# A change to a kernel

A Trainium2 kernel in raw Bass. Each change is traced through the code before it is run; then its result is given, and at the end why.

## The inputs

From the reference program:

~~~python
D_MODEL = 1024
BATCH = 1
SEQ = 256
DEPTH = 1
GRID_W = 64
CTX_LEN = 256
MIX_W = D_MODEL
F_GROUPS = 4
F_DIM = D_MODEL // 8
FOURIER_W = F_GROUPS * F_DIM
GDN_HEADS = 4
GDN_DK = D_MODEL // 8
GDN_DV = D_MODEL // 8
QK_W = GDN_HEADS * GDN_DK
V_W = GDN_HEADS * GDN_DV
IN_W = FOURIER_W + 2 * QK_W + 2 * V_W + 4 * GDN_HEADS
SHORT_CONV = 3
CHUNK = 64
D_FF = ((8 * D_MODEL // 3 + 127) // 128) * 128
EPS = 1e-6
DEPTH_2 = 2
N_MIXERS = 2
N_LAYERS_A = (DEPTH_2 + 1) // 2
N_LAYERS_B = DEPTH_2 // 2
PLE_DIM = 256
CONV_A_WIDTH = 3
D_RNN = D_MODEL
LRU_BLOCK = 256
N_LRU_BLOCKS = D_RNN // LRU_BLOCK
CONV_B_WIDTH = 4
RG_C = 8.0
N_GROUPS = 4
EXPERTS_PER_GROUP = 8
N_EXPERTS = N_GROUPS * EXPERTS_PER_GROUP
TOP_K = 2
D_EXPERT = 512
ROUTE_BLOCK = 128
_drawn_inputs = setup_inputs
def setup_inputs(seed=0):
    out = dict(first_inputs(seed))
    for name, value in second_inputs(seed + 1).items():
        if name != "x":
            out[name + "_2"] = value
    return out
def setup_inputs(seed=0):
    import zlib
    import numpy as np
    out = dict(_drawn_inputs(seed))
    spreads = {}
    factors = {'b_rgate_b_2': 59.177,
     'b_igate_b_2': 31.412,
     'b_router_group_2': 5.198,
     'b_router_expert_2': 4.119,
     'norm_ple_2': 3.757,
     'b_ple_gate_2': 31.043}
    for name, (base, spread) in spreads.items():
        noise = np.random.default_rng([zlib.crc32(name.encode()), seed]).standard_normal(out[name].shape)
        drawn = base * np.exp(spread * noise) if base else spread * noise
        out[name] = __import__('jax').numpy.asarray(drawn.astype(out[name].dtype))
    for name, factor in factors.items():
        out[name] = (out[name] * factor).astype(out[name].dtype)
    return out
~~~

## The kernel

This version passes the check below. Parts that the changes do not touch are left out, as marked.

~~~python
import math
import numpy as np
# ... lines 3 to 8 stand in the diff
ACT = mybir.ActivationFunctionType
AX = mybir.AxisListType.X
P = 128
D = 1024
KT = D // P
SEQ = 256
NH = SEQ // P
HEADS = 4
DFF = 2816
FT = DFF // P
# ... lines 19 to 25 left out
DE = 512
# ... lines 27 to 32 stand in the diff
LN_EXP, SILU, SIGMOID, GELU, EXP, SQRT = (
    f"{n}_and_others" for n in ("natural_log_exp", "silu", "sigmoid", "gelu_apprx_tanh", "exp", "sqrt"))
BANKS = 4
LOG1P = [1.0 / (2 * i + 1) for i in range(8)]
def layout(items):
    at, out = 0, {}
# ... lines 39 to 42 left out
PARAMS, PARAMS_N = layout([
# ... lines 44 to 49 left out
CONSTS, CONSTS_N = layout([
# ... lines 51 to 53 left out
FOURIER, FOURIER_N = layout([("cos_c", P), ("nsin_c", P), ("w_f", 4 * P), ("cos_l", 2 * SEQ), ("sin_l", 2 * SEQ)])
DENSE = [("ada0", 4, CHUNK), ("w_in", 5, CHUNK), ("fourier", 1, FOURIER_N), ("ada1", 4, CHUNK), ("ada2", 4, CHUNK), ("w_out", 2, CHUNK), ("w_up", 11, CHUNK),
# ... lines 56 to 61 stand in the diff
        ("out_b", 4), ("ple1", 8)]
def plan():
    first, n, use, at = {}, 0, {}, 0
    for name, count, _ in DENSE:
        first[name] = n
        n += 6 * PAIRS if name.startswith("moe") else count
    for name, count in USES:
        use[name] = at
        at += count
    free = {}
    for stage in ("ada0", "ada1", "ada2"):
        for c in range(4):
            free[first[stage] + c] = ("dense_full", use[stage] + max(1, 2 * c))
    for c, last in enumerate((4, 8, 10, 12, 14)):
        free[first["w_in"] + c] = ("dense_full", use["kv"] + last)
    free[first["fourier"]] = ("dense_full", use["dft_y"] + 2)
    for stage, users, per, n_chunks in (("w_out", "w_out", 2, 2), ("w_up", "up", 2, 11), ("w_in_a", "in_a", 2, 6),
# ... lines 79 to 86 stand in the diff
        free[first[f"ple{layer}"]] = ("dense_full", use[f"ple{layer}"] + 3)
        free[first[f"ple{layer}"] + 1] = ("dense_full", use[f"ple{layer}"] + 7)
        free[first[f"ple_w{layer}"]] = ("dense_full", use[f"ple{layer}"] + 8)
# ... lines 90 to 97 stand in the diff
])
SEMAPHORES = [
# ... lines 100 to 107 left out
    "tok_mm", "tok_sb", "tok_sb2", "mask_ready", "gates_ready", "lg_mm", "lg_sb", "lg_cols", "route_dve", "route_act", "rank_mm", "route_ready",
# ... lines 109 to 127 stand in the diff
        return params[:, at + a:at + (n if size is None else a + size)]
    def con(name):
        at, n = CONSTS[name]
        return consts[:, at:at + n]
    def wk(name, size=None, off=0):
        at, n = WORK[name]
        return work[:, at + off:at + off + (size or n)]
    def flat(at, n):
        assert at + n <= WORK_N
        return work[:, at:at + n]
# ... lines 138 to 142 left out
    ktok = wk("ktok").rearrange("p (u h d) -> p u h d", u=4, h=HEADS)
    vtok = wk("vtok").rearrange("p (u h d) -> p u h d", u=4, h=HEADS)
    ctxT = wk("ktok").rearrange("p (k t) -> p k t", k=KT)
    zs = wk("zs").rearrange("p (h t) -> p h t", h=HEADS)
    cat = wk("cat").rearrange("p (k t) -> p k t", k=KT)
    uT = wk("oT").rearrange("p (g t) -> p g t", g=4)
    state = wk("S").rearrange("p (d h e) -> p d h e", d=2, h=HEADS)
    oT = wk("oT").rearrange("p (h t) -> p h t", h=HEADS)
    neg = wk("masks", 2 * P).rearrange("p (d t) -> p d t", d=2)
    level = wk("masks", LEVELS * P, 2 * P).rearrange("p (l t) -> p l t", l=LEVELS)
    dtmp = wk("dtmp").rearrange("p (n d h t) -> p n d h t", n=4, d=2, h=HEADS)
# ... lines 154 to 159 left out
    sq2 = wk("dtmp").rearrange("p (k s t) -> p k s t", k=KT, s=2)
# ... lines 161 to 167 stand in the diff
    beta = wk("small", 32, 64).rearrange("p (u c) -> p u c", u=4)
# ... lines 169 to 175 left out
    yT = flat(0, 2048).rearrange("p (k t) -> p k t", k=KT)
    xnT, sq1 = xn[:, :, 0], xn[:, :, 1]
    prod = flat(2048, FT * SEQ).rearrange("p (f t) -> p f t", f=FT)
# ... lines 179 to 201 left out
    yg = flat(0, 2048).rearrange("p (k t) -> p k t", k=KT)
    uu = flat(2048, 2048).rearrange("p (k t) -> p k t", k=KT)
    rr, th, gi = ([flat(4096 + 2048 * (3 * d + i), 2048).rearrange("p (k t) -> p k t", k=KT) for d in range(2)]
                  for i in range(3))
# ... lines 206 to 215 stand in the diff
    block = ctx_block.__enter__()
# ... lines 217 to 226 stand in the diff
        for name, count, size in DENSE:
            base = FIRST[name]
# ... lines 229 to 234 left out
            gate, up = (t[w][layer].rearrange("e (p j) f -> e p (j f)", j=KT) for w in ("w_gate", "w_up"))
            down = t["w_down"][layer].rearrange("e (p j) f -> e p (j f)", j=4)
            chunks = (gate, gate, up, up, down, down)
            for c, w in enumerate(chunks):
# ... lines 239 to 245 stand in the diff
            sp.wait_ge(S["route_ready"], layer + 1)
            over = sp.value_load(flag[0:1, 0:1], min_val=0, max_val=1)
            with sp.If(over > 0):
                gate, up = (t[w][layer].rearrange("e (j p) f -> e p j f", p=P) for w in ("w_gate", "w_up"))
                down = t["w_down"][layer].rearrange("e (j p) f -> e p j f", p=P)
                with sp.Fori(0, E) as e:
                    sp.wait_ge(S[f"ov_down{layer}"], e * 2 + 1)
                    for c, (w, k) in enumerate(((gate, KT), (up, KT), (down, 4))):
                        sp.dma_start(ring[c][:].rearrange("p (j f) -> p j f", j=k), w[e]).then_inc(S[f"ov_full{layer}"], 16)
                sp.wait_ge(S[f"ov_down{layer}"], 2 * E + 1)
                sp.nop()
        sp.wait_ge(S["fin_ready"], 1)
        sp.dma_start(t["out"], yT).then_inc(S["out_store"], 16)
        sp.wait_ge(S["out_store"], 16)
    @block.tensor
    def _(pe):
        mm = nc.tensor.matmul
        count = {}
        def signal(ins, name):
            ins.then_inc(S[name], 1)
            count[name] = count.get(name, 0) + 1
            return count[name]
        def dense(n, tiles, ready=None):
            if n >= BANKS:
                released(pe, n - BANKS)
            for a, b, products in tiles:
                for k, (w, x) in enumerate(products):
                    if ready and a == 0:
# ... lines 274 to 287 stand in the diff
                    pe.wait_ge(S["sq_ready"], 4 * (count.get("norms", 0) + 1) + k // 2 + 1)
# ... lines 289 to 314 left out
        def ada_step(part, m):
            if m < 4:
                ada_rows(part, m)
            if m:
# ... lines 319 to 342 stand in the diff
        w_fourier = arrived(pe, FIRST["fourier"])
        def fo(name, a=0, n=None):
            at, size = FOURIER[name]
# ... lines 346 to 458 left out
                    signal(heads(a3, lambda h: kd[:, d, h], lambda h: vnew[:, d, h]), "ds_mm")
# ... lines 460 to 489 stand in the diff
                released(pe, moe.last_use[layer] - b)
# ... lines 491 to 520 left out
            def scatter(i):
# ... lines 522 to 524 left out
                for q in range(4):
                    if q in (0, 3):
                        pe.wait_ge(S["scat_add"], (i - 1) * 4 + (1 if q == 3 else 0) + layer * (4 * PAIRS + 5) + 1)
# ... lines 528 to 530 left out
                                  start=True, stop=True)
# ... lines 532 to 539 stand in the diff
            with pe.Fori(0, PAIRS) as i:
                pe.wait_ge(S["xg_act"], i + extra + 1)
                pe.wait_ge(S["xg_dve"], i + extra + 1)
                for c, b, sem in ((0, bank[0], "gate_mm"), (2, bank[1], "up_mm")):
# ... lines 544 to 548 left out
                    last.then_inc(S[sem], 1)
                pe.wait_ge(S["scat_add"], i * 4 + layer * (4 * PAIRS + 5) + 1)
# ... lines 551 to 598 left out
        def ple(layer):
# ... lines 600 to 608 stand in the diff
                    (SEQ * i, SEQ * i + SEQ, [(w[:, D * k + P * (2 * b + i):D * k + P * (2 * b + i) + P], pT[:, layer, k])
                                              for k in range(2)]) for i in range(2)])
        moe.last_use = [USE["out_a"] + 3, USE["out_b"] + 3]
# ... lines 612 to 618 stand in the diff
        for d in range(2):
            for j in range(KT):
                at = [((d * 4 + j // 2) * 2 + k) * 256 + P * (j % 2) for k in range(2)]
# ... lines 622 to 628 stand in the diff
    def bc(ap, shape):
        for _ in range(len(shape) - len(ap.shape)):
# ... lines 631 to 633 left out
    def _(act):
        count = {}
        def signal(ins, name):
            ins.then_inc(S[name], 1)
            count[name] = count.get(name, 0) + 1
            return count[name]
        def after(ins):
            act.wait_ge(S["act_step"], signal(ins, "act_step"))
        def free(ins, use):
            ins.then_inc(S[f"dense_free{use % BANKS}"], 1)
        def full(use):
            act.wait_ge(S["dense_full"], use + 1)
        def root(source, out, scale, sem, name):
            act.wait_ge(S[sem], count.get(sem + "s", 0) + 1)
            count[sem + "s"] = count.get(sem + "s", 0) + 1
            after(act.activation(out, source, ACT.Ln, bias=con("eps"), scale=scale))
            signal(act.activation(out, out, ACT.Exp, scale=-0.5), name)
        def squares(src, waits):
            functions(LN_EXP)
            for i, (sem, value) in enumerate(waits):
# ... lines 654 to 659 stand in the diff
        def functions(name):
# ... lines 661 to 663 left out
        act.dma_start(params[:], t["params"]).then_inc(S["param_load"], 16)
        act.dma_start(consts[:], t["consts"]).then_inc(S["const_load"], 16)
        act.wait_ge(S["param_load"], 16)
        act.wait_ge(S["zeroed"], 1)
# ... lines 668 to 673 stand in the diff
        for i in range(4):
            pair = slice(2 * i, 2 * i + 2)
# ... lines 676 to 689 stand in the diff
        functions(SILU)
        for i in range(8):
# ... lines 692 to 700 stand in the diff
        for b in range(2):
# ... lines 702 to 712 left out
        signal(act.activation(gtmp[1], gtmp[1], ACT.Exp, scale=-1.0), "ab_act")
# ... lines 714 to 739 left out
        for u in range(4):
# ... lines 741 to 746 stand in the diff
        for n in range(4):
# ... lines 748 to 758 left out
            for l in range(1, LEVELS):
                for d in range(2):
                    i = 2 * (LEVELS * n + l) + d
                    act.wait_ge(S["lvl_p"], i + 1)
                    signal(act.activation(pmat[:, d], by_head(banks[d][0]), ACT.Copy), "lvl_p_sb")
# ... lines 764 to 790 stand in the diff
            if j >= 2:
# ... lines 792 to 797 stand in the diff
# ... lines 798 to 811 left out
            with act.Fori(0, PAIRS) as i:
# ... lines 813 to 817 left out
                act.activation(hidT, bank[4][:], ACT.Copy).then_inc(S["ht_sb"], 1)
                act.wait_ge(S["down_mm"], i * 2 + 2 * done + 1)
                act.activation(ysb[:, 0:512], bank[6][:], ACT.Copy).then_inc(S["y_act"], 1)
                act.wait_ge(S["pwt_mm"], i + extra + 2)
                act.activation(pwt, bank[4][:, 0:SEQ], ACT.Copy).then_inc(S["pwt_sb"], 1)
            over = act.value_load(flag[0:1, 0:1], min_val=0, max_val=1)
            with act.If(over > 0):
                with act.Fori(0, E) as e:
                    for u in range(NH):
# ... lines 827 to 829 left out
# ... lines 830 to 836 stand in the diff
                full(n)
                for x in range(2):
                    j = 2 * b + x
# ... lines 840 to 855 stand in the diff
# ... lines 856 to 870 left out
# ... lines 871 to 882 stand in the diff
            return m.unsqueeze(1).to_broadcast(shape)
        for n in range(4):
# ... lines 885 to 889 left out
            for l in range(LEVELS):
                for d in range(2):
# ... lines 892 to 900 left out
                    if l == 1:
                        if n < 3:
                            pool.tensor_tensor(kd[:, d], ktok[:, u], bc(decayT[:, d, :, last], shape), ALU.mult)
                        if s:
# ... lines 905 to 910 stand in the diff
                pool.wait_ge(S["onehot"], i + extra + 1)
                pool.wait_ge(S["pwt_mm"], i + extra + 1)
# ... lines 913 to 918 stand in the diff
        count = {}
        def signal(ins, name):
            ins.then_inc(S[name], 1)
            count[name] = count.get(name, 0) + 1
            return count[name]
        def after(ins):
            dve.wait_ge(S["dve_step"], signal(ins, "dve_step"))
        def free(ins, use):
            ins.then_inc(S[f"dense_free{use % BANKS}"], 1)
        def full(use):
# ... lines 929 to 942 stand in the diff
                if k < KT:
                    signal(v.scalar_tensor_tensor(tmp[:, k % 4], yT[:, k], gain(k), rstd, ALU.mult, ALU.mult), "dve_step")
                if k:
                    dve.wait_ge(S["dve_step"], count["dve_step"] - (1 if k < KT else 0))
# ... lines 947 to 979 left out
# ... lines 980 to 986 stand in the diff
            signal(ins, "xn_scaled")
# ... lines 988 to 1035 left out
        shape = [P, HEADS, P]
# ... lines 1037 to 1039 left out
        for n in range(4):
# ... lines 1041 to 1054 left out
                signal(v.tensor_tensor(begc[:, d], beta[:, u, 4 * d:4 * d + 4], egcol[:, d], ALU.mult), "dve_step")
# ... lines 1056 to 1080 left out
            for d in range(2):
# ... lines 1082 to 1091 left out
                if n < 3:
                    dve.wait_ge(S["ds_mm"], e + 1)
                    if n == 0:
                        signal(v.tensor_copy(state[:, d], by_head(a3)), "s_ready")
# ... lines 1096 to 1110 stand in the diff
            free(v.tensor_tensor(prod[:, f], bank[n % BANKS][:, 0:SEQ], sgate[:, f % 2], ALU.mult), n)
        for f in range(FT):
# ... lines 1113 to 1116 left out
            for dy, dx in taps:
# ... lines 1118 to 1123 left out
                else:
# ... lines 1125 to 1132 stand in the diff
            x = full(n)
            dve.wait_ge(S["c_sb"], j + 1)
            ins = v.tensor_tensor(ch[:, j % 2], c_sb[:, j % 2], x[:, SEQ:2 * SEQ], ALU.mult)
# ... lines 1136 to 1138 left out
            if j % 2:
                n = USE["in_a"] + 3 * (j // 2) + 2
                x = full(n)
                for i in range(2):
# ... lines 1143 to 1148 stand in the diff
                x = full(n)
                pair = slice(2 * b, 2 * b + 2)
                free(v.tensor_tensor(hT[:, pair], hT[:, pair], x[:].rearrange("p (k t) -> p k t", k=2), ALU.add), n)
# ... lines 1152 to 1158 stand in the diff
            signal(v.memset(ysb[:, 0:512], 0.0), "y_act")
# ... lines 1160 to 1314 left out
        for d in range(2):
# ... lines 1316 to 1318 left out
            if d == 0:
# ... lines 1320 to 1326 stand in the diff
                       "dve_step")
# ... lines 1328 to 1335 stand in the diff
        roots()
# ... lines 1337 to 1360 left out
        size = 1 << l
# ... lines 1362 to 1376 left out
    w_in, conv = a["w_in"][0], a["w_qkv_conv"][0]
    both = np.stack([a["c"][0], a["c_ctx"]], 1)
# ... lines 1379 to 1393 left out
    params = np.concatenate([parts[n].reshape(P, -1) for n in PARAMS], 1)
    assert params.shape == (P, PARAMS_N) and consts.shape == (P, CONSTS_N) and masks.shape == (P, MASKS_N)
    dft["w_f"] = a["w_fourier"][0].transpose(1, 0, 2).reshape(P, -1)
    def chunks(w, width=512):
# ... lines 1398 to 1404 left out
    dense = ada[:4]
    dense += [c for n in (1024, 1536, 512, 2048, 0) for c in chunks(w_in[:, n:n + 512])]
    dense += [np.concatenate([dft[n] for n in FOURIER], 1)] + ada[4:]
    dense += chunks(a["w_out"][0]) + chunks(tile_order(a["w_up"][0], up_order)) + chunks(a["w_down"][0], P)
# ... lines 1409 to 1428 left out
~~~

## The check

Each version is built for the chip and then run in the instruction-level simulator with its race detector on. The run must end, and the outputs must be finite and agree with the reference within bounds. A version can fail by a data race, a semaphore race, a deadlock, NaN or inf, wrong values, a read of memory that it has not written, or a refusal by the build. The simulator fills memory that was never written with NaN and refuses most reads of bytes that still belong to an earlier tile.

## Change 1, to the kernel above

~~~diff
--- before.py
+++ after.py
@@ -3,6 +3,7 @@
 import concourse.bass as bass
 from concourse import mybir
 F32 = mybir.dt.float32
+F32R = mybir.dt.float32r
 I32 = mybir.dt.int32
 U32 = mybir.dt.uint32
 ALU = mybir.AluOpType
@@ -27,6 +28,7 @@
 SLOTS = 64
 PAIRS = E // 2
 RING = 6
+LOAD_SLOTS = 4
 CHUNK = 4096
 LEVELS = 7
 NEG = -1e30
@@ -56,6 +58,7 @@
          ("w_down", 8, FT * P), ("w_in_a", 6, CHUNK), ("w_out_a", 2, CHUNK), ("moe0", 0, 0), ("ple0", 2, CHUNK),
          ("ple_w0", 1, 2 * D), ("w_in_b", 4, CHUNK), ("gates", 2, CHUNK), ("w_out_b", 2, CHUNK), ("moe1", 0, 0),
          ("ple1", 2, CHUNK), ("ple_w1", 1, 2 * D)]
+SPLIT = ("w_in", "w_out", "w_up", "w_down", "w_in_a", "w_out_a", "ple0", "w_in_b", "w_out_b", "ple1")
 USES = [("ada0", 8), ("kv", 8), ("q", 2), ("z", 2), ("u", 2), ("dft_w", 2), ("vtok", 4), ("dft_b", 4),
         ("ada1", 8), ("dft_y", 2), ("ada2", 8), ("ktok", 4),
         ("w_out", 4), ("up", FT), ("down", 4), ("in_a", 12), ("out_a", 4), ("ple0", 8), ("in_b", 8), ("gates", 16),
@@ -79,8 +82,9 @@
                                         ("w_out_a", "out_a", 2, 2), ("w_in_b", "in_b", 2, 4), ("w_out_b", "out_b", 2, 2)):
         for c in range(n_chunks):
             free[first[stage] + c] = ("dense_full", use[users] + per * (c + 1))
-    for c in range(8):
-        free[first["w_down"] + c] = ("dense_full", use["down"] + c // 2 + 1)
+    for c in range(4):
+        free[first["w_down"] + 2 * c] = ("down_half", c + 1)
+        free[first["w_down"] + 2 * c + 1] = ("dense_full", use["down"] + c + 1)
     for c in range(2):
         free[first["gates"] + c] = ("dense_full", use["gates"] + 16)
     for layer in range(2):
@@ -90,8 +94,28 @@
         for c, (sem, per) in enumerate((("gate_mm", 1), ("gate_mm", 1), ("up_mm", 1), ("up_mm", 1), ("down_mm", 2), ("down_mm", 2))):
             for i in range(PAIRS):
                 free[first[f"moe{layer}"] + 6 * i + c] = (sem, per * (layer * PAIRS + i + 1))
-    return first, use, free
-FIRST, USE, FREE = plan()
+    slot, arrival, load_after, splits, high_slot, high_after = {}, {}, {}, [], {}, {}
+    loads, until, turn = [0] * RING, {}, 0
+    for name, count, _ in DENSE:
+        moe = name.startswith("moe")
+        for c in range(6 if moe else count):
+            n = first[name] + c
+            if moe:
+                r = c
+            elif name == "fourier":
+                r = RING - 1
+            else:
+                r, turn = turn % LOAD_SLOTS, turn + 1
+            slot[n], arrival[n], load_after[n] = r, 16 * (loads[r] + 1), until.get(r)
+            loads[r] += PAIRS if moe else 1
+            until[r] = free[n + 6 * (PAIRS - 1)] if moe else free[n]
+            if name in SPLIT:
+                r = LOAD_SLOTS + len(splits) % 2
+                high_slot[n], high_after[n] = r, until.get(r)
+                until[r] = free[n]
+                splits.append(n)
+    return first, use, free, slot, arrival, load_after, splits, high_slot, high_after
+FIRST, USE, FREE, SLOT, ARRIVAL, LOAD_AFTER, SPLITS, HIGH_SLOT, HIGH_AFTER = plan()
 WORK, WORK_N = layout([
     ("kc", 2048), ("vc", 2048), ("qc", 1024), ("ktok", 2048), ("vtok", 2048), ("zs", 1024), ("cat", 2048),
     ("S", 1024), ("oT", 1024), ("masks", MASKS_N), ("dtmp", 4096), ("small", 328),
@@ -109,19 +133,29 @@
     "onehot", "onehot_w", "gather_mm", "xg_act", "xg_dve", "gate_mm", "up_mm", "sg_sb", "hh_sb", "t_mm", "ht_sb",
     "down_mm", "y_act", "y_dve", "pwt_mm", "pwt_sb", "scat_mm", "scat_add", "moe_done",
     "lru_log", "lru_exp", "lru_var", "lru_sqrt", "lru_h", "fin_ready",
+    "down_half", "w_high", "w_low", "x_high", "prod_ready", "y_ready", "cat_gated", "lru_mul",
 ] + [f"slot_full{r}" for r in range(RING)] + [f"dense_free{b}" for b in range(BANKS)] \
   + [f"ov_{what}{layer}" for layer in range(2) for what in ("full", "gu", "sg", "hh", "t", "ht", "down", "add")]
 def build(nc, t):
     S = {name: nc.alloc_semaphore(name) for name in SEMAPHORES}
-    ring = [nc.alloc_sbuf_tensor(f"ring{r}", [P, CHUNK], F32) for r in range(RING)]
+    rounded = {}
+    def both_ways(name, shape):
+        tensor = nc.alloc_sbuf_tensor(name, shape, F32)
+        at = nc.sbuf_base - 4 * int(np.prod(shape[1:]))
+        rounded[tensor.name] = nc.alloc_sbuf_tensor_at(f"{name}_rounded", shape, F32R, offset=at)
+        return tensor
+    def rv(ap):
+        return bass.AP(rounded[ap.tensor.name], ap.offset, ap.ap)
+    ring = [both_ways(f"ring{r}", [P, CHUNK]) for r in range(RING)]
     bank = [nc.alloc_psum_tensor(f"bank{b}", [P, 512], F32) for b in range(8)]
     hT = nc.alloc_sbuf_tensor("hT", [P, KT, SEQ], F32)
-    xn = nc.alloc_sbuf_tensor("xn", [P, KT, 2, SEQ], F32)
-    params = nc.alloc_sbuf_tensor("params", [P, PARAMS_N], F32)
+    xn = both_ways("xn", [P, KT, 2, SEQ])
+    params = both_ways("params", [P, PARAMS_N])
     consts = nc.alloc_sbuf_tensor("consts", [P, CONSTS_N], F32)
-    work = nc.alloc_sbuf_tensor("work", [P, WORK_N], F32)
+    work = both_ways("work", [P, WORK_N])
     mod = nc.alloc_sbuf_tensor("mod", [P, 48, 2], F32)
     gains = nc.alloc_sbuf_tensor("gains", [P, 5, KT], F32)
+    w_abh = both_ways("w_abh", [P, KT * 16])
     flag = nc.alloc_sbuf_tensor("flag", [P, 1], I32)
     def par(name, a=0, size=None):
         at, n = PARAMS[name]
@@ -161,7 +195,7 @@
     sqk = wk("dtmp", 1024, 3072).rearrange("p (n t) -> p n t", n=2)
     ada_row = wk("cat", 1024, 1024).rearrange("p (m n) -> p m n", m=2)
     c_cols = wk("S", KT * 32).rearrange("p (k m) -> p k m", k=KT)
-    ab_rows = wk("dtmp", 512)
+    ab_rows = wk("S", 512, 512)
     fo_w = wk("dtmp", 1024).rearrange("p (x n) -> p x n", x=2)
     fo_b = wk("dtmp", 2048, 1024).rearrange("p (x u g e) -> p x u g e", x=2, u=2, g=4)
     ab = wk("small", 64, 0).rearrange("p (u c) -> p u c", u=4)
@@ -206,10 +240,18 @@
     a_sq = [xn[:, :, d] for d in range(2)]
     nls = flat(17408, 16)
     nlt = [flat(17424 + 16 * i, 16) for i in range(5)]
+    xh2 = wk("dtmp").rearrange("p (k s t) -> p k s t", k=KT, s=2)
+    cath = wk("ktok").rearrange("p (k t) -> p k t", k=KT)
+    prodh = flat(10240, FT * SEQ).rearrange("p (f t) -> p f t", f=FT)
+    yh = flat(4096, 2048).rearrange("p (k t) -> p k t", k=KT)
+    xh = sq1
     pT = flat(16384, 1024).rearrange("p (l k t) -> p l k t", l=2, k=2)
     def arrived(eng, n):
-        eng.wait_ge(S[f"slot_full{n % RING}"], 16 * (n // RING + 1))
-        return ring[n % RING]
+        eng.wait_ge(S[f"slot_full{SLOT[n]}"], ARRIVAL[n])
+        return ring[SLOT[n]]
+    def parts_of(n):
+        size = FT * P if FIRST["w_down"] <= n < FIRST["w_down"] + 8 else CHUNK
+        return (0, size // 2), (size // 2, size)
     def released(eng, n):
         eng.wait_ge(S[f"dense_free{n % BANKS}"], n // BANKS + 1)
     ctx_block = nc.Block()
@@ -217,10 +259,10 @@
     @block.sync
     def _(sp):
         def load(n, src, size):
-            if n >= RING:
-                sem, value = FREE[n - RING]
+            if LOAD_AFTER[n]:
+                sem, value = LOAD_AFTER[n]
                 sp.wait_ge(S[sem], value)
-            sp.dma_start(ring[n % RING][:, 0:size], src).then_inc(S[f"slot_full{n % RING}"], 16)
+            sp.dma_start(ring[SLOT[n]][:, 0:size], src).then_inc(S[f"slot_full{SLOT[n]}"], 16)
         sp.dma_start(ctxT, t["ctx"]).then_inc(S["ctx_load"], 16)
         sp.dma_start(hT[:], t["x"]).then_inc(S["x_load"], 16)
         seen = 0
@@ -239,7 +281,7 @@
                 load(base + c, w[c % 2], CHUNK)
             with sp.Fori(1, PAIRS) as i:
                 for c, w in enumerate(chunks):
-                    r = (base + c) % RING
+                    r = SLOT[base + c]
                     sem, value = FREE[base + c]
                     sp.wait_ge(S[sem], value + (i - 1) * (2 if c >= 4 else 1))
                     sp.dma_start(ring[r][:], w[i * 2 + c % 2]).then_inc(S[f"slot_full{r}"], 16)
@@ -274,14 +316,32 @@
                         pe.wait_ge(S[ready[0]], ready[1] + k)
                     last = mm(bank[n % BANKS][:, a:b], w, x, start=k == 0, stop=k == len(products) - 1)
             assert signal(last, "dense_full") == n + 1
+        def dense_split(use, tiles, x, ready, n_k=KT, width=512):
+            if use >= BANKS:
+                released(pe, use - BANKS)
+            n = x[0][0].shape[-1]
+            for i, (chunk, tile) in enumerate(tiles):
+                out = bank[use % BANKS][:, n * i:n * i + n]
+                high, low = ring[HIGH_SLOT[chunk]], ring[SLOT[chunk]]
+                for k in range(n_k):
+                    if k in (0, n_k // 2):
+                        pe.wait_ge(S["w_low"], 2 * SPLITS.index(chunk) + (1 if k == 0 else 2))
+                    if ready and i == 0:
+                        pe.wait_ge(S[ready[0]], ready[1] + k)
+                    at = k * width + tile * P
+                    for j, (w, part) in enumerate(((high, 0), (high, 1), (low, 0))):
+                        last = mm(out, rv(w[:, at:at + P]), rv(x[part][k]), start=k == 0 and j == 0,
+                                  stop=k == n_k - 1 and j == 2)
+                if n_k == FT and i == 0:
+                    signal(last, "down_half")
+            assert signal(last, "dense_full") == use + 1
         def weights(n, tile, n_k=KT, width=512):
             w = arrived(pe, n)
             return [w[:, k * width + tile * P:k * width + tile * P + P] for k in range(n_k)]
-        def projection(stage, chunk, uses, x, ready=None):
+        def projection(stage, chunk, uses, x, ready):
             for b in range(uses):
-                tiles = [weights(FIRST[chunk] + b // 2, (2 * b + i) % 4) for i in range(2)]
-                dense(USE[stage] + b, [(SEQ * i, SEQ * i + SEQ, list(zip(tiles[i], x))) for i in range(2)],
-                      ready if b == 0 else None)
+                dense_split(USE[stage] + b, [(FIRST[chunk] + b // 2, (2 * b + i) % 4) for i in range(2)], x,
+                            None if b else ready)
         def sum_squares():
             for k in range(KT):
                 if k % 2 == 0:
@@ -319,24 +379,24 @@
                 ada_columns(part, m - 1)
         for m in range(5):
             ada_step(0, m)
-        both = [xn[:, k].rearrange("p s t -> p (s t)") for k in range(KT)]
-        w_ab = par("w_ab").rearrange("p (k c) -> p k c", k=KT)
+        both = [[x[:, k].rearrange("p s t -> p (s t)") for k in range(KT)] for x in (xh2, xn)]
+        w_ab = [w.rearrange("p (k c) -> p k c", k=KT) for w in (w_abh[:], par("w_ab"))]
         for k in range(KT):
             pe.wait_ge(S["xn_ready"], k + 1)
-            last = mm(bank[7][0:16, :], w_ab[:, k], both[k], start=k == 0, stop=k == KT - 1)
+            for j, (w, x) in enumerate(((0, 0), (0, 1), (1, 0))):
+                last = mm(bank[7][0:16, :], rv(w_ab[w][:, k]), rv(both[x][k]), start=k == 0 and j == 0,
+                          stop=k == KT - 1 and j == 2)
         signal(last, "ab_mm")
         for i in range(8):
-            w = weights(FIRST["w_in"] + i // 4, i % 4)
-            dense(USE["kv"] + i, [(0, 512, list(zip(w, both)))])
+            dense_split(USE["kv"] + i, [(FIRST["w_in"] + i // 4, i % 4)], both, None)
         pe.wait_ge(S["ab_sb"], 1)
         for u in range(4):
             last = nc.tensor.transpose(bank[6][:, 16 * u:16 * u + 16], ab_rows[0:16, P * u:P * u + P], ident[0:16, 0:16])
         signal(last, "ab_cols")
-        x_lat = [xn[:, k, 1] for k in range(KT)]
+        x_lat = [[x[:, k, 1] for k in range(KT)] for x in (xh2, xn)]
         def four(stage, c):
             for b in range(2):
-                tiles = [weights(FIRST["w_in"] + c, 2 * b + i) for i in range(2)]
-                dense(USE[stage] + b, [(SEQ * i, SEQ * i + SEQ, list(zip(tiles[i], x_lat))) for i in range(2)])
+                dense_split(USE[stage] + b, [(FIRST["w_in"] + c, 2 * b + i) for i in range(2)], x_lat, None)
         four("q", 2)
         four("z", 3)
         four("u", 4)
@@ -460,30 +520,23 @@
         for b in range(2):
             pe.wait_ge(S["o_sq"], b + 1)
             signal(mm(bank[4 + b][:], ones, sqk[:, b], start=True, stop=True), "o_ss")
-        pe.wait_ge(S["cat_ready"], 4)
-        projection("w_out", "w_out", 4, [cat[:, k] for k in range(KT)])
+        projection("w_out", "w_out", 4, [[x[:, k] for k in range(KT)] for x in (cath, cat)], ("cat_ready", 1))
         xs = [xnT[:, k] for k in range(KT)]
+        xparts = [[x[:, k] for k in range(KT)] for x in (xh, xnT)]
         def norm_input():
             sum_squares()
             n_normed[0] += 1
             return "xn_ready", KT * (n_normed[0] - 1) + 1
         sum_squares()
         ready = norm_input()
-        projection("up", "w_up", FT, xs, ready)
-        for b in range(BANKS):
-            released(pe, USE["up"] + FT - 1 - b)
+        projection("up", "w_up", FT, xparts, ready)
         for b in range(4):
-            tiles = []
-            for i in range(2):
-                w = arrived(pe, FIRST["w_down"] + 2 * b + i)
-                tiles.append((SEQ * i, SEQ * i + SEQ, [(w[:, P * k:P * k + P], prod[:, k]) for k in range(FT)]))
-            dense(USE["down"] + b, tiles)
+            dense_split(USE["down"] + b, [(FIRST["w_down"] + 2 * b + i, 0) for i in range(2)],
+                        [[x[:, k] for k in range(FT)] for x in (prodh, prod)], None if b else ("prod_ready", 1), FT, P)
         sum_squares()
         ready = norm_input()
-        projection("in_a", "w_in_a", 12, xs, ready)
-        for b in range(2):
-            released(pe, USE["in_a"] + 11 - b)
-        projection("out_a", "w_out_a", 4, [yT[:, k] for k in range(KT)])
+        projection("in_a", "w_in_a", 12, xparts, ready)
+        projection("out_a", "w_out_a", 4, [[x[:, k] for k in range(KT)] for x in (yh, yT)], ("y_ready", 1))
         def moe(layer):
             pe.wait_ge(S["xn_ready"], norm_input()[1] + KT - 1)
             for b in range(BANKS):
@@ -532,8 +585,8 @@
                     last.then_inc(S["scat_mm"], 1)
             def arrived_pair(i, c):
                 n = FIRST[f"moe{layer}"] + c
-                pe.wait_ge(S[f"slot_full{n % RING}"], i * 16 + 16 * (n // RING + 1))
-                return ring[n % RING]
+                pe.wait_ge(S[f"slot_full{SLOT[n]}"], i * 16 + ARRIVAL[n])
+                return ring[SLOT[n]]
             pe.wait_ge(S["tok_sb"], 2 * (layer + 1))
             pe.wait_ge(S["tok_sb2"], 2 * (layer + 1))
             gather(0)
@@ -600,9 +653,8 @@
             ready = norm_input()
             for b in range(4):
                 chunk = FIRST[f"ple{layer}"] + b // 2
-                tiles = [weights(chunk, (2 * b + i) % 4) for i in range(2)]
-                dense(USE[f"ple{layer}"] + 2 * b, [(SEQ * i, SEQ * i + SEQ, list(zip(tiles[i], xs))) for i in range(2)],
-                      None if b else ready)
+                dense_split(USE[f"ple{layer}"] + 2 * b, [(chunk, (2 * b + i) % 4) for i in range(2)], xparts,
+                            None if b else ready)
                 w = arrived(pe, FIRST[f"ple_w{layer}"])
                 pe.wait_ge(S["p_load"], 16)
                 dense(USE[f"ple{layer}"] + 2 * b + 1, [
@@ -612,7 +664,7 @@
         moe(0)
         ple(0)
         ready = norm_input()
-        projection("in_b", "w_in_b", 8, xs, ready)
+        projection("in_b", "w_in_b", 8, xparts, ready)
         for b in range(4):
             released(pe, USE["in_b"] + b)
         wr, wi = (arrived(pe, FIRST["gates"] + x) for x in range(2))
@@ -622,7 +674,7 @@
                 dense(USE["gates"] + KT * d + j, [
                     (SEQ * x, SEQ * x + SEQ, [(w[:, at[k]:at[k] + P], uu[:, 2 * (j // 2) + k]) for k in range(2)])
                     for x, w in enumerate((wr, wi))])
-        projection("out_b", "w_out_b", 4, [rr[0][:, k] for k in range(KT)], ("lru_h", 1))
+        projection("out_b", "w_out_b", 4, [[rr[d][:, k] for k in range(KT)] for d in (1, 0)], ("lru_h", 1))
         moe(1)
         ple(1)
         sum_squares()
@@ -654,6 +706,30 @@
                 act.wait_ge(S[sem], value)
                 signal(act.activation(sq1[:, 2 * i:2 * i + 2], src[:, 2 * i:2 * i + 2], ACT.Square), "sq_ready")
             root(bank[4][:, 0:SEQ], bank[5][:, 0:SEQ], 1.0 / D, "ss_ready", "rstd_ready")
+        def split_next():
+            n = SPLITS[count.get("splits", 0)]
+            count["splits"] = count.get("splits", 0) + 1
+            w = arrived(act, n)
+            if HIGH_AFTER[n]:
+                sem, value = HIGH_AFTER[n]
+                act.wait_ge(S[sem], value)
+            for a, b in parts_of(n):
+                signal(act.activation(rv(ring[HIGH_SLOT[n]][:, a:b]), w[:, a:b], ACT.Copy), "w_high")
+        def high(out, x):
+            signal(act.activation(rv(out), x, ACT.Copy), "x_high")
+        def scaled_input(at=None):
+            first = count.get("scaled", KT)
+            count["scaled"] = first + KT
+            for k in range(KT + 1):
+                if k < KT:
+                    act.wait_ge(S["xn_scaled"], first + k + 1)
+                    if at is None:
+                        high(xh[:, k], xnT[:, k])
+                        continue
+                    signal(act.activation(xnT[:, k], xnT[:, k], ACT.Identity, bias=mod[:, at + k, 0:1]), "act_step")
+                if k and at is not None:
+                    act.wait_ge(S["act_step"], count["act_step"] - (1 if k < KT else 0))
+                    high(xh[:, k - 1], xnT[:, k - 1])
         def uses_free(first):
             return [(f"dense_free{n % BANKS}", n // BANKS + 1) for n in range(first, first + 4)]
         held = {}
@@ -668,6 +744,7 @@
         signal(act.activation(c_cols[:, :, 0:2], par("c").rearrange("p (k m) -> p k m", k=KT), ACT.Silu), "c_cols")
         functions(LN_EXP)
         signal(act.activation(alog_e, par("a_log"), ACT.Exp), "ab_act")
+        high(w_abh[:], par("w_ab"))
         act.wait_ge(S["const_load"], 16)
         act.wait_ge(S["ctx_load"], 16)
         act.wait_ge(S["x_load"], 16)
@@ -676,14 +753,17 @@
             act.activation(sq2[:, pair, 0], ctxT[:, pair], ACT.Square)
             signal(act.activation(sq2[:, pair, 1], hT[:, pair], ACT.Square), "sq_ready")
         root(bank[4][:], bank[5][:], 1.0 / D, "ss_ready", "rstd_ready")
-        def shifts(at, count_before, sequences):
-            for k in range(KT):
-                act.wait_ge(S["xn_scaled"], count_before + k + 1)
-                for s in sequences:
-                    column = mod[:, at + k, (1 - s if len(sequences) == 2 else 0):][:, 0:1]
-                    last = act.activation(xn[:, k, s], xn[:, k, s], ACT.Identity, bias=column)
-                signal(last, "xn_ready")
-        shifts(0, 0, (0, 1))
+        split_next()
+        for k in range(KT + 1):
+            if k < KT:
+                act.wait_ge(S["xn_scaled"], k + 1)
+                for s in range(2):
+                    last = act.activation(xn[:, k, s], xn[:, k, s], ACT.Identity, bias=mod[:, k, 1 - s:2 - s])
+                signal(last, "act_step")
+            if k:
+                act.wait_ge(S["act_step"], count["act_step"] - (1 if k < KT else 0))
+                high(xh2[:, k - 1], xn[:, k - 1])
+        split_next()
         act.dma_start(wk("masks"), t["masks"]).then_inc(S["mask_load"], 16)
         act.wait_ge(S["ab_mm"], 1)
         signal(act.activation(ab_rows[0:16, :], bank[7][0:16, :], ACT.Copy), "ab_sb")
@@ -692,9 +772,12 @@
             released(act, USE["kv"] + i)
             x = (kc if i < 4 else vc)[:, i % 4]
             signal(act.activation(x, x, ACT.Silu), "silu_ready")
+            if i in (3, 7):
+                split_next()
         for b in range(2):
             released(act, USE["q"] + b)
             signal(act.activation(qc[:, 2 * b:2 * b + 2], qc[:, 2 * b:2 * b + 2], ACT.Silu), "silu_ready")
+        split_next()
         for b in range(2):
             full(USE["z"] + b)
             free(act.activation(wk("zs", 512, 512 * b), bank[(USE["z"] + b) % BANKS][:], ACT.Silu), USE["z"] + b)
@@ -741,6 +824,8 @@
             n = USE["ktok"] + u
             full(n)
             free(act.activation(wk("ktok", 512, 512 * u), bank[n % BANKS][:], ACT.Copy), n)
+        split_next()
+        split_next()
         banks = [[bank[0], bank[1], bank[4], bank[5]], [bank[2], bank[3], bank[6], bank[7]]]
         def by_head(b):
             return b[:].rearrange("p (h t) -> p h t", h=HEADS)
@@ -764,27 +849,45 @@
             for d in range(2):
                 act.wait_ge(S["vn_mm"], 2 * n + d + 1)
                 signal(act.activation(vnew[:, d], by_head(banks[d][1]), ACT.Copy), "vn_sb")
+        for k in range(4):
+            high(cath[:, k], cat[:, k])
         act.wait_ge(S["o_ready"], 4)
         for b in range(2):
             signal(act.activation(sqk[:, b], wk("oT", 512, 512 * b), ACT.Square), "o_sq")
         for b in range(2):
             root(bank[4 + b][:], bank[6 + b][:], 1.0 / P, "o_ss", "o_rstd")
+        for h in range(HEADS):
+            act.wait_ge(S["cat_gated"], h + 1)
+            high(cath[:, 4 + h], cat[:, 4 + h])
         act.dma_start(pT, t["p"]).then_inc(S["p_load"], 16)
         def rows(stage):
             for b in range(4):
                 n = USE[stage] + b
+                if stage == "down":
+                    split_next()
                 full(n)
                 free(act.activation(yT[:, 2 * b:2 * b + 2], bank[n % BANKS][:], ACT.Copy), n)
+                if stage == "down" or b % 2:
+                    split_next()
             squares(yT, uses_free(USE[stage]))
         rows("w_out")
         squares(hT, [("h_ready", 2 * i + 2) for i in range(4)])
-        shifts(24, KT, (0,))
+        scaled_input(24)
         functions(SILU)
         for f in range(FT):
+            if f % 2:
+                full(USE["up"] + f)
+                split_next()
             act.wait_ge(S["ffn_conv"], f + 1)
             signal(act.activation(sgate[:, f % 2], acc[:, f % 4], ACT.Silu), "ffn_silu")
+            if f:
+                released(act, USE["up"] + f - 1)
+                high(prodh[:, f - 1], prod[:, f - 1])
+        released(act, USE["up"] + FT - 1)
+        high(prodh[:, FT - 1], prod[:, FT - 1])
         rows("down")
         squares(hT, [("h_ready", 8 + 2 * i + 2) for i in range(4)])
+        scaled_input()
         for j in range(KT):
             n = USE["in_a"] + 3 * (j // 2) + j % 2
             full(n)
@@ -792,6 +895,13 @@
                 m = USE["in_a"] + 3 * ((j - 2) // 2) + j % 2
                 released(act, m)
             signal(act.activation(c_sb[:, j % 2], bank[n % BANKS][:, 0:SEQ], ACT.Copy), "c_sb")
+            if j in (1, 2, 3, 5, 6, 7):
+                split_next()
+            if j in (3, 5, 7):
+                released(act, USE["in_a"] + 3 * (j // 2) - 1)
+                high(yh[:, j - 3:j - 1], yT[:, j - 3:j - 1])
+        released(act, USE["in_a"] + 11)
+        high(yh[:, 6:8], yT[:, 6:8])
         def moe(layer):
             squares(hT, uses_free(USE[("out_a", "out_b")[layer]]))
             for m in (0, 2):
@@ -830,7 +940,10 @@
                         act.activation(hidT, bank[4][:], ACT.Copy).then_inc(S[f"ov_ht{layer}"], 1)
         def ple(layer):
             held.clear()
+            split_next()
+            split_next()
             squares(hT, [("moe_done", layer + 1)] * 4)
+            scaled_input()
             functions(SIGMOID)
             for b in range(4):
                 n = USE[f"ple{layer}"] + 2 * b
@@ -840,16 +953,23 @@
                     last = act.activation(gsb[:, j], bank[n % BANKS][:, SEQ * x:SEQ * x + SEQ], ACT.Sigmoid,
                                           bias=par("b_ple", 8 * layer + j, 1))
                 free(last, n)
+                if layer == 0 and b % 2:
+                    split_next()
         moe(0)
         ple(0)
         squares(hT, [("h_ready", 16 + i + 1) for i in range(4)])
+        scaled_input()
         act.wait_ge(S["lru_log"], 1)
         signal(act.activation(nlt[1], nlt[1], ACT.Exp, scale=-1.0), "lru_exp")
         functions(GELU)
+        split_next()
+        split_next()
         for b in range(4):
             n = USE["in_b"] + 4 + b
             full(n)
             free(act.activation(yg[:, 2 * b:2 * b + 2], bank[n % BANKS][:], ACT.Gelu_apprx_tanh), n)
+            if b == 1:
+                split_next()
         functions(SIGMOID)
         for i in range(2 * KT + 1):
             if i < 2 * KT:
@@ -871,12 +991,26 @@
         for d in range(2):
             act.wait_ge(S["lru_var"], d + 1)
             signal(act.activation(th[d], th[d], ACT.Sqrt, scale=-1.0), "lru_sqrt")
+        split_next()
+        for k in range(KT):
+            act.wait_ge(S["lru_mul"], k + 1)
+            high(rr[1][:, k], rr[0][:, k])
         moe(1)
         ple(1)
         squares(hT, [("h_ready", 20 + i + 1) for i in range(4)])
     @block.gpsimd
     def _(pool):
         pool.memset(wk("S", KT * 32), 0.0).then_inc(S["zeroed"], 1)
+        n_split = [0]
+        def split_low(chunks):
+            for _ in range(chunks):
+                n = SPLITS[n_split[0]]
+                for i, (a, b) in enumerate(parts_of(n)):
+                    pool.wait_ge(S["w_high"], 2 * n_split[0] + i + 1)
+                    w = ring[SLOT[n]][:, a:b]
+                    pool.tensor_tensor(rv(w), w, rv(ring[HIGH_SLOT[n]][:, a:b]), ALU.subtract).then_inc(S["w_low"], 1)
+                n_split[0] += 1
+        split_low(5)
         pool.wait_ge(S["mask_load"], 16)
         shape = [P, HEADS, P]
         def heads(m):
@@ -905,6 +1039,7 @@
                             pool.tensor_tensor(qd[:, d], qd[:, d], qc[:, :, P * half:P * half + P], ALU.mult)
                         pool.tensor_tensor(xmat[:, d], vtok[:, u], bc(beta[:, u, 4 * d:4 * d + 4], shape), ALU.mult)\
                             .then_inc(S["g_pool"], 1)
+        split_low(2 + 11 + 8 + 6 + 2)
         for layer in range(2):
             done, extra = layer * PAIRS, layer * (PAIRS + 1)
             with pool.Fori(0, PAIRS) as i:
@@ -913,6 +1048,7 @@
                 for u in range(NH):
                     last = pool.tensor_tensor(onehw[:, u], oneh[:, u], bc(wgt[:, u, bass.ds(i * 2, 2)], [P, 2, SLOTS]), ALU.mult)
                 last.then_inc(S["onehot_w"], 1)
+            split_low((2 + 4 + 2, 2)[layer])
     @block.vector
     def _(dve):
         v = nc.vector
@@ -929,14 +1065,21 @@
             dve.wait_ge(S["dense_full"], use + 1)
             return bank[use % BANKS]
         rstd = bank[5][:, 0:SEQ]
+        def low(x, high, name):
+            count["highs"] = count.get("highs", 0) + 1
+            dve.wait_ge(S["x_high"], count["highs"])
+            signal(v.tensor_tensor(rv(x), x, rv(high), ALU.subtract), name)
         def roots():
             count["roots"] = count.get("roots", 0) + 1
             dve.wait_ge(S["rstd_ready"], count["roots"])
-        def scaled(src, gain, ready="xn_ready"):
+        def scaled(src, gain, split=True):
             roots()
-            for k in range(KT):
-                ins = v.scalar_tensor_tensor(xnT[:, k], src[:, k], gain(k), rstd, ALU.mult, ALU.mult)
-                signal(ins, ready)
+            for k in range(KT + 2):
+                if k < KT:
+                    signal(v.scalar_tensor_tensor(xnT[:, k], src[:, k], gain(k), rstd, ALU.mult, ALU.mult),
+                           "xn_scaled" if split else "xn_ready")
+                if k >= 2 and split:
+                    low(xnT[:, k - 2], xh[:, k - 2], "xn_ready")
         def residual(gain):
             roots()
             for k in range(KT + 1):
@@ -980,7 +1123,12 @@
         roots()
         dve.wait_ge(S["ctx_load"], 16)
         dve.wait_ge(S["x_load"], 16)
-        for k in range(KT):
+        low(par("w_ab"), w_abh[:], "dve_step")
+        for k in range(KT + 2):
+            if k >= 2:
+                low(xn[:, k - 2], xh2[:, k - 2], "xn_ready")
+            if k >= KT:
+                continue
             for s, src in enumerate((ctxT, hT)):
                 ins = v.scalar_tensor_tensor(xn[:, k, s], src[:, k], gains[:, s, k:k + 1], bank[5][:, SEQ * s:SEQ * s + SEQ],
                                              ALU.mult, ALU.mult)
@@ -1096,15 +1244,19 @@
                     else:
                         after(v.tensor_tensor(pmat[:, d], state[:, d], bc(egl[:, d], shape), ALU.mult))
                         signal(v.tensor_tensor(state[:, d], pmat[:, d], by_head(a3), ALU.add), "s_ready")
+        for k in range(4):
+            low(cat[:, k], cath[:, k], "cat_ready")
         for b in range(2):
             dve.wait_ge(S["o_rstd"], b + 1)
             o = wk("oT", 512, 512 * b)
             after(v.scalar_tensor_tensor(o, o, par("g_gdn"), bank[6 + b][:], ALU.mult, ALU.mult))
             for i in range(2):
                 h = 2 * b + i
-                signal(v.tensor_tensor(cat[:, 4 + h], oT[:, h], zs[:, h], ALU.mult), "cat_ready")
+                signal(v.tensor_tensor(cat[:, 4 + h], oT[:, h], zs[:, h], ALU.mult), "cat_gated")
+        for h in range(HEADS):
+            low(cat[:, 4 + h], cath[:, 4 + h], "cat_ready")
         residual(lambda k: gains[:, 3, k:k + 1])
-        scaled(hT, lambda k: gains[:, 2, k:k + 1], "xn_scaled")
+        scaled(hT, lambda k: gains[:, 2, k:k + 1])
         def gated(f):
             n = USE["up"] + f
             dve.wait_ge(S["ffn_silu"], f + 1)
@@ -1125,8 +1277,17 @@
                     after(ins)
             if f:
                 gated(f - 1)
+            if f >= 2:
+                low(prod[:, f - 2], prodh[:, f - 2], "prod_ready")
         gated(FT - 1)
+        for f in (FT - 2, FT - 1):
+            low(prod[:, f], prodh[:, f], "prod_ready")
         residual(lambda k: gains[:, 4, k:k + 1])
+        def low_pair(k):
+            count["highs"] += 1
+            dve.wait_ge(S["x_high"], count["highs"])
+            for i in (k, k + 1):
+                signal(v.tensor_tensor(rv(yT[:, i]), yT[:, i], rv(yh[:, i]), ALU.subtract), "y_ready")
         scaled(hT, lambda k: par("norm_mix", k, 1))
         for j in range(KT):
             n = USE["in_a"] + 3 * (j // 2) + j % 2
@@ -1143,6 +1304,9 @@
                     m = j - 1 + i
                     ins = v.tensor_tensor(yT[:, m], x[:, SEQ * i:SEQ * i + SEQ], cu[:, m % 4], ALU.mult)
                 free(ins, n)
+                if j > 1:
+                    low_pair(j - 3)
+        low_pair(6)
         def add_output(stage):
             for b in range(4):
                 n = USE[stage] + b
@@ -1152,7 +1316,7 @@
         add_output("out_a")
         def moe(layer):
             done, extra = layer * PAIRS, layer * (PAIRS + 1)
-            scaled(hT, lambda k: par("norm_ffn", 8 * layer + k, 1))
+            scaled(hT, lambda k: par("norm_ffn", 8 * layer + k, 1), False)
             for m in (1, 3):
                 dve.wait_ge(S["tok_mm"], 4 * layer + m + 1)
                 signal(v.tensor_copy(xtok[:, m // 2, 512:1024], bank[m][:]), "tok_sb2")
@@ -1320,7 +1484,7 @@
                 for j in range(KT):
                     last = v.tensor_tensor_scan(gi[0][:, j], rr[0][:, j], th[0][:, j], 0.0, ALU.mult, ALU.add)
         back = slice(None, None, -1)
-        for i in range(KT + 2):
+        for i in range(KT + 4):
             before = count["dve_step"]
             if i < KT:
                 signal(v.tensor_tensor_scan(gi[1][:, i, back], rr[1][:, i, back], th[1][:, i, back], 0.0, ALU.mult, ALU.add),
@@ -1328,8 +1492,10 @@
             dve.wait_ge(S["dve_step"], before)
             if 1 <= i <= KT:
                 signal(v.tensor_tensor(rr[0][:, i - 1], gi[0][:, i - 1], gi[1][:, i - 1], ALU.add), "dve_step")
-            if i >= 2:
-                signal(v.tensor_tensor(rr[0][:, i - 2], rr[0][:, i - 2], yg[:, i - 2], ALU.mult), "lru_h")
+            if 2 <= i < KT + 2:
+                signal(v.tensor_tensor(rr[0][:, i - 2], rr[0][:, i - 2], yg[:, i - 2], ALU.mult), "lru_mul")
+            if i >= 4:
+                low(rr[0][:, i - 4], rr[1][:, i - 4], "lru_h")
         add_output("out_b")
         moe(1)
         ple(1)
~~~

### Trace

1. The hunks, in order.
- `F32R`, `LOAD_SLOTS = 4`, `SPLIT`: constants.
- `plan`: even `w_down` chunks freed by `down_half`; loads use ring slots 0-3, fourier slot 5, moe slots 0-5; high parts alternate slots 4 and 5.
- Eight new semaphores; `both_ways` and `rv` alias ring, `xn`, `params`, `work`, `w_abh` as float32r.
- `ab_rows` moves to `S` 512-1023; new `xh2` (dtmp), `cath` (ktok), `prodh` (10240-15871), `yh` (4096-6143), `xh` (= `sq1`).
- SP: `load` and the moe loop use `SLOT`, `LOAD_AFTER`.
- PE: `dense_split`, three matmuls per k; the `cat_ready` wait and the `released` waits before down and out_a give way to `ready` waits.
- ACT: `split_next`, `high`, `scaled_input` replace `shifts`.
- Pool: `split_low`. DVE: `low`, `low_pair`, longer loops, `cat_gated`, `lru_mul`.

2. Split counts. `SPLIT` holds 5+2+11+8+6+2+2+4+2+2 = 44 chunks. Pool runs 5, 29, 8, 2 = 44. ACT numbers: 0-4 (w_in), 5-6 after ktok, 7-8 in `rows("w_out")`, 9-19 at odd f, 20-27 in `rows("down")`, 28-33 in in_a, 34-37 in `ple(0)`, 38-41 around in_b, 42-43 in `ple(1)`. All three agree.

3. Halves. `parts_of` cuts at 2048, and PE waits again at k = 4, `at` = 2048. For `w_down` the cut is 1408 and k = 11 gives 11·128 = 1408. `w_low` 2s+1 and 2s+2 cover exactly the columns read.

4. Can w_in deadlock? Slots are 0,1,2,3,0, freed by ada0 uses, then kv+4. Split 2 (i = 3) needs kv+4, implied by `released(kv+3)`. Split 3 needs kv+8; kv uses 4-7 need only split 1. Split 4 needs kv+10, reached after q. Fourier loads into slot 5 after kv+12, the end of split 3's high part. Split 5 writes slot 5 after dft_y+2. Each wait points backwards in `USES`.

5. FFN. At f = 1, `full(up+1)` gives up+2, the `HIGH_AFTER` of w_up chunk 2. At f = 17 chunk 10 is split, serving uses 20 and 21. At f = 19 and 21, w_down 0 and 1 need up+20 and up+22, both just waited for. ACT at f waits `released(up+f-1)`, which `gated(f-1)` gives; DVE's `low(prod[f-2])` needs the high from ACT trip f-1. In `rows("down")`, b = 0 splits w_down 2 after `down_half` 1, which PE signals before it needs chunk 1. At b = 3 split 26 needs `down_half` 4. No cycle forms.

6. in_a. j = 1: `full` gives +2, split 28 needs +2. j = 3: split 30 needs +6; use 5 needs use 1 released, done by DVE at its j = 1. j = 7: split 33 needs +12; use 11 needs use 7 released and chunk 5, split at j = 5. `high(yh[0:2])` follows `released(+2)`, the instruction that ends the writes of `yT[0:2]`; DVE's `low_pair(0)` comes after it frees use 5, so it holds nothing ACT needs. `y_ready` reaches 8, covering the two removed waits.

7. ple0 to out_b. The turn counter gives ple0 slots 2,3, ple_w0 slot 0, in_b 1,2,3,0, gates 1,2, out_b 3,0. Split 36 (b = 1) needs ple+3, split 37 ple+7. Splits 38 and 39 need in_b+2 and +4 and stand after `lru_log`; where DVE signals `lru_log` is left out. Split 40 needs in_b+6, given by `full(in_b+5)`. Moe loads into slots 4 and 5 wait out_a+2 and +4; splits 34 and 35 wait `down_mm` 32. The overflow path touches ring 0-2 only, away from the high slots.

8. `x_high` order. ACT: 1, 8, 4, 4, 8, 22, 8, 4, 8, 8, 8, 8. DVE: `w_ab` 1, first norm 8, cat 4+4, 8, 22, 8, four `low_pair`, then ple0 8, in_b 8, lru 8, ple1 8; the `scaled` calls of ple and in_b are left out and are counted at the default `split=True`. `xn_ready` still gains 8 per norm, now from DVE alone, so one engine meets each wait. In the first norm `low(k-2)` precedes scaling k, while ACT's high k-2 needs only `xn_scaled` k. That closes.

9. Same-engine reads after writes. ACT's Identity then `high` is guarded by `act.wait_ge(S["act_step"], count - 1)`, which names trip k-1. In the LRU loop the product at i reads the sum of trip i-1, covered by `before`; `low(i-4)` waits `x_high`, itself behind `lru_mul`. ACT overwrites `rr[1][:, k]` after `lru_mul` k+1, and scan k was waited for a trip earlier. `low(par("w_ab"))` signals `dve_step` only; PE waits for `xn_ready` from a later DVE instruction. The Trainium skill ("PSUM — Partial Sum Buffer") calls the VectorE queue strict FIFO but does not state completion order. The low of `xn[0]` waits a high that follows scaling 0 and ACT's wait.

10. Overwrites by high parts. `xh` replaces `sq1` after `xn_scaled`, behind `rstd_ready` and `ss_ready`, so PE has finished the squares. `xh2` replaces `sq2` after `root` likewise. Later dtmp users: `fo_w` follows u in `USES`; the first write of `sqk` (dtmp 3072-4095) is left out. `cath` replaces ktok after the last `vn_mm`; Pool's printed ktok read is limited to `n < 3`. `ab_rows` avoids `c_cols` (0-255). The layouts of `acc`, `sgate`, `c_sb`, `ch`, `cu` against `prodh` and `yh` are left out.

11. Names. Every `rv` operand of a matmul was last written through `rv`: high slots by ACT, low slots by Pool in place, activations by `high` and `low`, `w_abh` whole. No printed line reads under the F32 name bytes last written through `rv`; moe's `scaled(..., False)` rewrites `xnT` as F32 first. The alias offset `nc.sbuf_base - 4 * size` is right only if allocation adds no tail padding; the allocator is not printed.

12. PSUM and arithmetic. Tile i = 1 starts after tile 0's group has stopped, so its `start` clears bits only. `signal` is attached once per matmul: `down_half` on tile 0, `dense_full` on tile 1. The sum high·high + high·low + low·high drops only low·low. For out_b the order `(1, 0)` puts `rr[1]` (high) first, as `dense_split` expects.

13. Legality and space. Pool touches SBUF only. No DMA has a float32r destination. Whether ScalarE, VectorE and GpSimd may write or read float32r, and whether a 16-column float32r stationary operand is accepted, the Trainium skill does not say; this stays open. SBUF grows by 512 bytes per partition; the total cannot be formed.

14. Weighing. No printed line yields a certain fault. Counts, slots and waits agree throughout. The open risks, by order of meeting: a build refusal of float32r operands, then an overlap with an unprinted buffer. The riskiest new access is ACT's write into `ring[HIGH_SLOT[n]]` while PE may still read it, closed by `act.wait_ge(S[sem], value)` on `HIGH_AFTER[n]`. The forecast is a pass, with moderate confidence.

Verdict before the run: it passes the check (chance of passing: 57 in 100).

### Result

The version passed the check.

## Why change 1 passed

A near version read memory that it had not written, or went out of bounds:

~~~text
RuntimeError: Attempt to read data for sbuf tensor w_abh (id: 28) accessed memory that's potentially conflicting with
  - w_abh_rounded_58 (line 145, 
~~~

From that version to this one:

~~~diff
--- before.py
+++ after.py
@@ -1009,5 +1009,5 @@
                     pool.wait_ge(S["w_high"], 2 * n_split[0] + i + 1)
                     w = ring[SLOT[n]][:, a:b]
-                    pool.tensor_tensor(rv(w), w, ring[HIGH_SLOT[n]][:, a:b], ALU.subtract).then_inc(S["w_low"], 1)
+                    pool.tensor_tensor(rv(w), w, rv(ring[HIGH_SLOT[n]][:, a:b]), ALU.subtract).then_inc(S["w_low"], 1)
                 n_split[0] += 1
         split_low(5)
@@ -1069,5 +1069,5 @@
             count["highs"] = count.get("highs", 0) + 1
             dve.wait_ge(S["x_high"], count["highs"])
-            signal(v.tensor_tensor(rv(x), x, high, ALU.subtract), name)
+            signal(v.tensor_tensor(rv(x), x, rv(high), ALU.subtract), name)
         def roots():
             count["roots"] = count.get("roots", 0) + 1
@@ -1288,5 +1288,5 @@
             dve.wait_ge(S["x_high"], count["highs"])
             for i in (k, k + 1):
-                signal(v.tensor_tensor(rv(yT[:, i]), yT[:, i], yh[:, i], ALU.subtract), "y_ready")
+                signal(v.tensor_tensor(rv(yT[:, i]), yT[:, i], rv(yh[:, i]), ALU.subtract), "y_ready")
         scaled(hT, lambda k: par("norm_mix", k, 1))
         for j in range(KT):
~~~

The easiest place to break was the double naming of SBUF bytes. `both_ways` gives each buffer an F32 tensor and a `_rounded` float32r alias at the same offset. The simulator treats them as two tiles and refuses most reads of bytes that belong to the other one; this rule comes from the check's description and the message.

ACT's `high` writes only through the alias: `act.activation(rv(out), x, ACT.Copy)`. In the near version DVE's `low` read `high` under the plain name. Its first call, `low(par("w_ab"), w_abh[:], "dve_step")`, thus read `w_abh`, which no printed line writes under that name; the bytes belonged to the alias after `high(w_abh[:], par("w_ab"))`. That matches the message naming `w_abh` and `w_abh_rounded_58`. The passing version reads `rv(high)`, the name that wrote the bytes. The other input, `x`, is safe: `params` was loaded by DMA under its F32 name.

The edits in `split_low` and `low_pair` close the same pattern for the ring and `yh`; a failure there alone is not run. On a chip both names are meant to address the same bytes, so the fault is likely the checker's; not run.

`dense_split` omits low·low, a product of two rounding remainders, which is a precision loss. How the chip rounds float32r is not settled by this pass.

The trace in hindsight. Step 11 decided it: high parts are written and read through `rv`. Its words "No printed line reads under the F32 name bytes last written through `rv`" are likely borne out, since the simulator refuses most such reads and the version passed, but they depend on the order of writes: `high(xh2[:, k - 1], xn[:, k - 1])` writes dtmp through `rv`, and the printed `wk("dtmp", ...)` views escape where rewritten first, partly in left-out lines, or, as `sq2`, where read before; likewise the LRU scans and `rr[1]`, which are read before, not after.

Step 11's alias offset and step 13's float32r legality and space are settled for the build and simulator only. Steps 7, 8 and 10 rested on left-out lines. The counts 44, 1408 and the slot turns recount correctly.

To carry over. Where a change aliases SBUF bytes under a second tensor name, check for every read, including the second input of a subtraction, that the last write used the same name; the simulator refused `w_abh` read after a write through its alias.
